# A change to a kernel

A Trainium2 kernel in raw Bass. Each change is traced through the code before it is run; then its result is given, and at the end why.

## The inputs

From the reference program:

~~~python
D_MODEL = 1024
BATCH = 1
SEQ = 1024
DEPTH = 1
RET_HEADS = 4
RET_DK = 128
RET_DV = 256
GLA_HEADS = 4
GLA_DK = 128
GLA_DV = 256
GLA_GATE_RANK = 16
GLA_GATE_NORMALIZER = 16.0
CHUNK = 128
N_BRANCHES = 2
N_EXPERTS = 16
EC_CAPACITY_FACTOR = 2
D_FF = 2816
ROPE_THETA = 10000.0
NORM_EPS = 1e-6
RET_QK = RET_HEADS * RET_DK
RET_V = RET_HEADS * RET_DV
GLA_QK = GLA_HEADS * GLA_DK
GLA_V = GLA_HEADS * GLA_DV
IN_SPLITS = (RET_QK, RET_QK, RET_V, RET_V,
             GLA_QK, GLA_QK, GLA_V, GLA_V, 2 * GLA_GATE_RANK,
             N_BRANCHES * D_MODEL)
D_IN = sum(IN_SPLITS)
kernel_name = 'hybrid_retention_gla_ec_moe_encoder'
_drawn_inputs = setup_inputs
def setup_inputs(seed: int = 0) -> dict:
    key = jax.random.key(seed)
    ks = jax.random.split(key, 24)
    L, D = DEPTH, D_MODEL
    f32 = jnp.float32
    def dense(k, shape, fan_in):
        return jax.random.normal(k, shape, f32) * fan_in ** -0.5
    def gain(k, shape):
        return 1.0 + 0.02 * jax.random.normal(k, shape, f32)
    gamma0 = 1.0 - 2.0 ** (-5.0 - np.arange(RET_HEADS))
    logit0 = jnp.asarray(np.log(gamma0) - np.log1p(-gamma0), f32)
    return {
        'x': jax.random.normal(ks[0], (BATCH, SEQ, D), f32),
        'positions': jnp.broadcast_to(jnp.arange(SEQ, dtype=jnp.int32), (BATCH, SEQ)),
        'norm_mix': gain(ks[1], (L, D)),
        'w_in': dense(ks[2], (L, D, D_IN), D),
        'ret_decay_fwd': logit0 + 0.05 * jax.random.normal(ks[3], (L, RET_HEADS), f32),
        'ret_decay_bwd': logit0 + 0.05 * jax.random.normal(ks[4], (L, RET_HEADS), f32),
        'ret_norm': gain(ks[5], (L, RET_V)),
        'gla_gate_w_fwd': dense(ks[6], (L, GLA_GATE_RANK, GLA_QK), GLA_GATE_RANK),
        'gla_gate_b_fwd': 0.1 * jax.random.normal(ks[7], (L, GLA_QK), f32),
        'gla_gate_w_bwd': dense(ks[8], (L, GLA_GATE_RANK, GLA_QK), GLA_GATE_RANK),
        'gla_gate_b_bwd': 0.1 * jax.random.normal(ks[9], (L, GLA_QK), f32),
        'gla_norm': gain(ks[10], (L, GLA_V)),
        'w_branch_ret': dense(ks[11], (L, RET_V, D), RET_V),
        'w_branch_gla': dense(ks[12], (L, GLA_V, D), GLA_V),
        'w_out': dense(ks[13], (L, D, D), D),
        'norm_ffn': gain(ks[14], (L, D)),
        'w_router': dense(ks[15], (L, D, N_EXPERTS), D),
        'w_gate': dense(ks[16], (L, N_EXPERTS, D, D_FF), D),
        'w_up': dense(ks[17], (L, N_EXPERTS, D, D_FF), D),
        'w_down': dense(ks[18], (L, N_EXPERTS, D_FF, D), D_FF),
        'norm_final': gain(ks[19], (D,)),
    }
def setup_inputs(seed=0):
    import zlib
    import numpy as np
    out = dict(_drawn_inputs(seed))
    spreads = {}
    factors = {'ret_norm': 5.868,
     'gla_gate_b_fwd': 4.179,
     'gla_gate_b_bwd': 4.279,
     'gla_norm': 6.069,
     'norm_ffn': 3.961,
     'norm_final': 2.833}
    for name, (base, spread) in spreads.items():
        noise = np.random.default_rng([zlib.crc32(name.encode()), seed]).standard_normal(out[name].shape)
        drawn = base * np.exp(spread * noise) if base else spread * noise
        out[name] = jnp.asarray(drawn.astype(out[name].dtype))
    for name, factor in factors.items():
        out[name] = (out[name] * factor).astype(out[name].dtype)
    return out
~~~

## The kernel

This version passes the check below. Parts that the changes do not touch are left out, as marked.

~~~python
import itertools
from contextlib import ExitStack
import numpy as np
import concourse.bass as bass
from concourse import mybir
ALU = mybir.AluOpType
ACT = mybir.ActivationFunctionType
F32 = mybir.dt.float32
F32R = mybir.dt.float32r
I32 = mybir.dt.int32
U32 = mybir.dt.uint32
AX_X = mybir.AxisListType.X
P = 128
SEQ = 1024
D = 1024
NT = SEQ // P
KC = D // P
HEADS = 4
DK = 128
# ... lines 20 to 25 left out
QK_SCALE = DK ** -0.5
# ... lines 27 to 31 left out
C_IDENT, C_AHEAD, C_BEHIND, C_ROW = 0, 128, 256, 384
C_UPTO, C_AFTER = 640, 768
C_INV_FREQ, C_COL, C_EPS, C_CHUNK, C_ONE = 896, 897, 899, 900, 901
N_CONST = 904
# ... lines 36 to 53 left out
class Chain:
# ... lines 55 to 58 left out
    def mark(self, ins):
        self.n += 1
        ins.then_inc(self.sem, 1)
# ... lines 62 to 72 left out
def product(nc, out, x, w, x_at, w_at, chunks=KC, start=True, stop=True):
    for kc in range(chunks):
        for xi, wi in ((0, 0), (0, 1), (1, 0)):
            last = nc.tensor.matmul(out, x_at(x[xi], kc), w_at(w[wi], kc),
                                    start=start and kc == 0 and (xi, wi) == (0, 0),
                                    stop=stop and kc == chunks - 1 and (xi, wi) == (1, 0))
    return last
def mixer(nc, sems, x_in, x, consts, norm_mix, w_in, decay, ret_norm, positions, gate_w, gate_b, gla_norm, w_branches,
          w_out, norm_ffn, w_router, cst, store, affinity, sums, x_mid, h_mid):
    HD, SLOTS, RAW = 2 * HEADS, 3, 2
# ... lines 83 to 88 stand in the diff
        return ((0, 0), (1, 0), (0, 1), (1, 1)) if hd == 0 else ((0, 0), (0, 1), (1, 0), (1, 1))
    def middle_of(hd):
        if hd + 1 < HD:
            fill = [("A", hd + 1, i) for i in range(4)]
        else:
            fill = [("R", 0, i) for i in range(4)]
        s = [("S", hd, i) for i in range(NT - 1)]
        z = [("Z", hd + 1, i) for i in range(4)]
        if hd == 0:
            return [fill[0], *s[0:2], fill[1], *s[2:4], fill[2], *s[4:7], fill[3]]
        if HEADS <= hd + 1 < HD:
            return [*s[0:2], fill[0], *s[2:4], fill[1], *s[4:6], z[0], fill[2], s[6], z[1], fill[3], *z[2:4]]
# ... lines 101 to 107 stand in the diff
            units += [("E", hd - 1, u) for u in range(16)]
            blocks += [("E", hd - 1, 0), ("B", hd, 0), ("B", hd, 1), ("E", hd - 1, 1)]
        else:
            blocks += [("B", hd, 0), ("B", hd, 1)]
        if hd + 1 < HD:
            units += [("A", hd + 1, i) for i in range(4)]
            blocks += [("A", hd + 1, 0), ("A", hd + 1, 1)]
        else:
            units += [("R", 0, u) for u in range(4)]
            blocks += [("R", 0, 0), ("R", 0, 1)]
        units += [("C", hd, i) for i in range(4)]
# ... lines 119 to 149 left out
    with ExitStack() as ctx:
        sb = lambda n, s, d=F32: ctx.enter_context(nc.sbuf_tensor(f"m_{n}", s, d))
        sem = lambda n: sems.enter_context(nc.semaphore(f"m_{n}"))
        psum = lambda n, s: ctx.enter_context(nc.psum_tensor(f"m_{n}", s, F32))
# ... lines 154 to 157 left out
        hT = [sb(f"hT{k}", [P, KC, SEQ], F32R) for k in range(2)]
        hT_at = nc.sbuf_base - 8 * KC * SEQ
        area = sb("area", [P, 20992])
        area_at = nc.sbuf_base - 4 * 20992
# ... lines 162 to 165 left out
        stage_at = nc.sbuf_base - 4 * 4 * HALF
# ... lines 167 to 169 left out
        gains = [sb(f"gain{b}", [P, KC]) for b in range(2)]
        mix_gain = sb("mix_gain", [P, KC])
        ffn_gain = sb("ffn_gain", [P, KC])
        router = sb("router", [P, KC, EXPERTS])
        stat = sb("stat", [P, 6, NT])
# ... lines 175 to 182 left out
        logit = sb("logit", [P, NT, EXPERTS])
        peak = sb("peak", [P, 3, NT])
        proj = [psum(f"proj{b}", [P, HALF]) for b in range(2)]
        work = [psum(f"work{b}", [P, HALF]) for b in range(2)]
        out = psum("out", [P, NT, DV])
# ... lines 188 to 195 stand in the diff
        tmp = at("tmp", area_at, 4096, [P, 2, SEQ])
        qd = at("qd", area_at, 6144, [P, 2, SEQ])
        kd = at("kd", area_at, 8192, [P, 2, SEQ])
        qw = at("qw", area_at, 10240, [P, 2, SEQ])
        kw = at("kw", area_at, 12288, [P, NT, 2, DK])
        o_n = at("o_n", area_at, 12288, [P, NT, DV])
        v_sb = at("v", area_at, 14336, [P, NT, DV])
        probs_ret = at("probs_ret", area_at, 4096, [P, NT, P])
        probs_gla = at("probs_gla", area_at, 6144, [P, NT, P])
        states = at("states", area_at, 17408, [P, 2, NT - 1, DV])
        oT = [at(f"oT{k}", area_at, 16384 + 2048 * k, [P, 2, SEQ], F32R) for k in range(2)]
        rows = at("rows", area_at, 7168, [P, HEADS, 2, P])
        dists = at("dists", area_at, 9216, [P, HEADS, P])
        x_sb = at("x", area_at, 12288, [P, NT, D])
# ... lines 210 to 220 left out
        ident = cst[:, C_IDENT:C_IDENT + P]
        const_in = sem("const_in")
        gain_in = sem("gain_in")
        ones_ready = sem("ones_ready")
# ... lines 225 to 233 left out
        x_normed = sem("x_normed")
        h_high = sem("h_high")
        proj_done = sem("proj_done")
        proj_taken = [sem(f"proj_taken{b}") for b in range(2)]
        work_done = sem("work_done")
# ... lines 239 to 257 left out
        r_in = [sem(f"r_in{j}") for j in range(KC)]
# ... lines 259 to 293 left out
        def proj_bank(u):
            return proj[nth_unit[u] % 2]
        def work_bank(u):
            if u[0] == "N":
                n = nth_work[u] % 6
                return work[n][:] if n < 2 else out[:, 2 * n - 4:2 * n - 2, :].rearrange("p a e -> p (a e)")
            return work[nth_work[u] % 2]
        def wait_proj(eng, u):
            eng.wait_ge(proj_done, nth_unit[u] + 1)
        def wait_work(eng, u):
            eng.wait_ge(work_done, nth_work[u] + 1)
        def wait_proj_taken(eng, u):
            eng.wait_ge(proj_taken[nth_unit[u] % 2], nth_unit[u] // 2 + 1)
        def wait_work_taken(eng, u):
            eng.wait_ge(work_taken[nth_work[u] % 2], nth_work[u] // 2 + 1)
        def proj_took(ins, u):
            ins.then_inc(proj_taken[nth_unit[u] % 2], 1)
        def work_took(ins, u):
            ins.then_inc(work_taken[nth_work[u] % 2], 1)
        def wait_slot_free(eng, n):
# ... lines 314 to 319 left out
            if kind == "A":
                last = max(k for k, (w, _) in enumerate(qk_order(hd)) if w == i)
                wait_proj(eng, ("A", hd, last))
# ... lines 323 to 326 left out
            elif kind == "L":
                wait_proj(eng, ("L", 0, 1))
# ... lines 329 to 352 left out
        def _(sp):
            w = w_in[0].rearrange("(c p) n -> p c n", p=P)
            def load(n):
                kind, hd, i = blocks[n]
                b, h = hd // HEADS, hd % HEADS
                if n >= RAW:
                    sp.wait_ge(w_split, n - RAW + 1)
# ... lines 360 to 365 left out
                elif kind == "O":
                    c = 1 if hd == 2 else 0
                    src = w_out[0][2 * P * i:2 * P * (i + 1), c * HALF:(c + 1) * HALF
                                   ].rearrange("(c p) n -> p c n", p=P)
                elif kind == "L":
                    src = w[:, :, GATE_A:GATE_A + RANKS]
                else:
                    if kind == "A":
                        c0 = ((RET_Q, GLA_Q)[b], (RET_K, GLA_K)[b])[i] + h * DK
                    elif kind == "C":
                        c0 = (RET_G, GLA_G)[b] + h * DV + i * P
                    else:
                        c0 = GATE_LOGITS + (D if kind == "G" else 0) + i * P
                    src = w[:, :, c0:c0 + P]
# ... lines 380 to 391 stand in the diff
            sp.dma_start(pos_i[:], positions.to_broadcast([P, SEQ])).then_inc(table_in, 16)
            for k in range(2):
                sp.dma_start(lg[:, k, :], decay[k].to_broadcast([P, HEADS])).then_inc(table_in, 16)
            for b, gain in enumerate((ret_norm, gla_norm)):
                sp.dma_start(gains[b][:], gain).then_inc(small_in, 16)
            sp.dma_start(router[:], w_router[0].rearrange("(c p) n -> p c n", p=P)).then_inc(small_in, 16)
            with nc.allow_non_contiguous_dma(reason="a column of gains"):
                sp.dma_start(ffn_gain[:], norm_ffn[0].rearrange("(c p) -> p c", p=P)).then_inc(small_in, 16)
            for n in range(2, len(blocks)):
                load(n)
            for t in range(NT):
                sp.wait_ge(mid_taken, NT + t + 1)
                sp.dma_start(x_mid[t * P:(t + 1) * P, :], x_t[:, t, :]).then_inc(x_stored, 16)
                sp.wait_ge(h_normed, t + 1)
                sp.dma_start(h_mid[t * P:(t + 1) * P, :], h2[:, t % 4]).then_inc(h_stored[t % 4], 16)
        @block.gpsimd
        def _(pool):
# ... lines 409 to 445 left out
            for u in range(16):
# ... lines 447 to 451 left out
                if u == 3:
                    pool.dma_start(gain_row[:], norm_ffn.to_broadcast([P, D])).then_inc(row_in, 16)
# ... lines 454 to 457 left out
        def _(act):
            chain = Chain(act, act_chain)
            split = itertools.count()
            def split_high():
                n = next(split)
                act.wait_ge(w_loaded[n % RAW], 16 * (n // RAW + 1))
                wait_slot_free(act, n)
                nc.scalar.activation(part_block(n, 0), raw_block(n), ACT.Copy).then_inc(w_high, 1)
            def square(t):
                act.wait_ge(x_in[t], 16)
                if t:
                    act.wait_ge(x_squared, t)
                nc.scalar.activation(junk[:], x_sb[:, t, :], ACT.Square, accum_out=stat[:, 0, t:t + 1]
                                     ).then_inc(x_squared, 1)
            def root(g):
# ... lines 473 to 485 stand in the diff
                at = slice(half * HALF, half * HALF + HALF)
                scale, h0 = 1.0 if w else QK_SCALE, DK // 2
                wait_proj(act, u)
                nc.scalar.activation(swapped_sb[0:h0, 2 * w + half, :], proj_bank(u)[h0:DK, :], ACT.Copy, scale=scale)
                nc.scalar.activation(swapped_sb[h0:DK, 2 * w + half, :], proj_bank(u)[0:h0, :], ACT.Copy, scale=scale
                                     ).then_inc(swapped, 1)
                proj_took(nc.scalar.activation((qd, kd)[w][:, 0, at], proj_bank(u)[:], ACT.Copy, scale=scale), u)
            def take_qk(hd, i):
                u = ("A", hd, i)
                w, half = qk_order(hd)[i]
                at = slice(half * HALF, half * HALF + HALF)
                scale = 1.0 if w else QK_SCALE
# ... lines 498 to 510 left out
            def take_rank(half):
                u = ("L", 0, half)
                wait_proj(act, u)
                nc.scalar.activation(low_stack[0:STACKED, half * HALF:(half + 1) * HALF], proj_bank(u)[0:STACKED, :],
                                     ACT.Copy).then_inc(low_high, 1)
# ... lines 516 to 534 left out
            def high_of_flip(hd, i):
# ... lines 536 to 538 left out
                nc.scalar.activation(oT[0][:, i // 2, at], lit_sb[:, n % 4], ACT.Copy).then_inc(o_high, 1)
            def take_keys(hd):
                for i in range(2):
# ... lines 542 to 544 left out
                    for k in range(2):
                        ins = nc.scalar.activation(kw[:, 4 * i:4 * i + 4, k, :], src, ACT.Copy,
                                                   scale=cols[:, hd, k:k + 1])
                    work_took(ins, u)
            def read_gate(hd, i):
# ... lines 550 to 553 left out
                ins = nc.scalar.activation(tmp[:, i // 2, (i % 2) * HALF:(i % 2) * HALF + HALF], work_bank(u)[:], ACT.Abs)
# ... lines 555 to 558 left out
                else:
                    ins.then_inc(z_read, 1)
            def exp_near(hd, k, of_keys):
# ... lines 562 to 566 left out
                else:
                    nc.scalar.activation(kd[:, k, :], tmp[:, k, :], ACT.Exp, scale=-1.0).then_inc(exp_done, 1)
# ... lines 569 to 573 left out
                    nc.scalar.activation(dec_gla[:, k, :],
                                         curve[:, k, :].rearrange("p (n i) -> p n i", i=P)[:, :, last], ACT.Exp)
                else:
                    nc.scalar.activation(tmp[:, k, :], tmp[:, k, :], ACT.Exp).then_inc(exp_done, 1)
            act.wait_ge(ones_ready, 1)
# ... lines 579 to 611 stand in the diff
            nc.scalar.activation(lt[:, 0], lt[:, 0], ACT.Ln, bias=1.0).then_inc(act_tables, 1)
            take_rank(0)
            take_first_qk(2)
            split_high()
            split_high()
            take_first_qk(3)
# ... lines 618 to 620 left out
            nc.scalar.activation(dec_ret[:], lt[:, 3], ACT.Exp, scale=float(P))
            for k in range(2):
                nc.scalar.activation(cols[:, :, k], lt[:, 3, k, :], ACT.Exp, scale=cst[:, C_COL + k:C_COL + k + 1])
            for h in range(HEADS):
                for k in range(2):
                    ins = nc.scalar.activation(rows[:, h, k, :], cst[:, C_ROW + k * P:C_ROW + (k + 1) * P], ACT.Exp,
                                               scale=lt[:, 3, k, h:h + 1])
            ins.then_inc(act_tables, 1)
# ... lines 629 to 695 left out
            def high_of_merged(i):
                act.wait_ge(gated, i + 1)
                at = slice((i % 2) * HALF, (i % 2) * HALF + HALF)
                nc.scalar.activation(mT[0][:, i // 2, at], gla_sum[:, i % 4], ACT.Copy).then_inc(m_high, 1)
# ... lines 700 to 706 left out
            def square_mid(t, c):
# ... lines 708 to 710 left out
                nc.scalar.activation(lit_sb[:, 0], x_t[:, t, c * HALF:(c + 1) * HALF], ACT.Square,
                                     accum_out=stat[:, c, t:t + 1]).then_inc(mid_squared, 1)
# ... lines 713 to 718 left out
            def root_mid(g):
                act.wait_ge(mid_meaned, g + 1)
                at = slice(*MID_GROUPS[g])
                nc.scalar.activation(stat[:, 2, at], stat[:, 3, at], ACT.Sqrt).then_inc(mid_rooted, 1)
# ... lines 723 to 734 left out
            def exp_of(part):
                act.wait_ge(shifted, part + 1)
                nc.scalar.activation(logit[:, SOFT[part], :], logit[:, SOFT[part], :], ACT.Exp).then_inc(exped, 1)
# ... lines 738 to 754 left out
            for b in range(2):
                u = ("T", 0, b)
                wait_work(act, u)
                nc.scalar.activation(affinity[32 * b:32 * b + EXPERTS, :], work_bank(u)[0:EXPERTS, :], ACT.Copy)
        @block.vector
        def _(dve):
            chain = Chain(dve, dve_chain)
            split = itertools.count()
            def split_low():
                n = next(split)
                dve.wait_ge(w_high, n + 1)
                nc.vector.tensor_tensor(part_block(n, 1), raw_block(n), part_block(n, 0), ALU.subtract
                                        ).then_inc(w_split, 1)
            def root_of_x(g):
                at = slice(*GROUPS[g])
                dve.wait_ge(x_squared, GROUPS[g][1])
                nc.vector.tensor_scalar(stat[:, 3, at], stat[:, 0, at], 1.0 / D, EPS, ALU.mult, ALU.add
# ... lines 772 to 787 stand in the diff
                for half in range(2):
                    wait_proj_taken(dve, ("A", 0, qk_order(0).index((w, half))))
                nc.vector.tensor_tensor(dst, dst, curve[:, 0, :], ALU.mult)
                chain.link(nc.vector.tensor_tensor(other, other, curve[:, 1, :], ALU.mult))
                nc.vector.tensor_tensor(dst, dst, other, ALU.add).then_inc(roped, 2)
            def rope(hd, i):
                u = ("A", hd, i)
                w, half = qk_order(hd)[i]
                at = slice(half * HALF, half * HALF + HALF)
                dst = (qd, kd)[w][:, 0, at]
                dve.wait_ge(swapped, 4 * hd + i + 1)
                proj_took(nc.vector.scalar_tensor_tensor(out=dst, in0=proj_bank(u)[:], scalar=1.0 if w else QK_SCALE,
# ... lines 800 to 819 left out
            def take_scores(hd, part):
# ... lines 821 to 830 left out
                for i in (2 * part, 2 * part + 1):
# ... lines 832 to 834 left out
                    for k, c in enumerate((C_UPTO, C_AFTER)):
                        mask = cst[:, c:c + P].bitcast(U32).unsqueeze(1).to_broadcast([P, 2, P])
                        ins = nc.vector.copy_predicated(probs_of(hd)[:, 2 * i:2 * i + 2, :], mask, src[:, :, k, :])
# ... lines 838 to 855 left out
            def sum_gate(k):
                one = cst[:, C_ONE:C_ONE + 1].to_broadcast([P, P])
                for n in range(NT):
                    to, of = curve[:, k, n * P:(n + 1) * P], tmp[:, k, n * P:(n + 1) * P]
                    if k:
                        to, of = to[:, ::-1], of[:, ::-1]
                    ins = nc.vector.tensor_tensor_scan(to, one, of, 0.0, ALU.mult, ALU.add)
                chain.mark(ins)
            def middle(k):
                chain.wait()
                mid = P // 2 if k == 0 else P // 2 - 1
                nc.vector.tensor_tensor(diff(k), cum(k), cum(k)[:, :, mid:mid + 1].to_broadcast([P, NT, P]),
                                        ALU.subtract).then_inc(diff_done, 1)
            def weigh_near(hd, k):
                dve.wait_ge(exp_done, 4 * (hd - HEADS) + k + 1)
                last = P - 1 if k == 0 else 0
                nc.vector.tensor_tensor(diff(k), cum(k)[:, :, last:last + 1].to_broadcast([P, NT, P]), cum(k),
                                        ALU.subtract).then_inc(diff_done, 1)
# ... lines 874 to 879 left out
            def weigh_rows(hd):
# ... lines 881 to 883 left out
                for k in range(2):
                    ins = nc.vector.tensor_tensor(qw[:, k, :].rearrange("p (n i) -> p n i", i=P),
                                                  qd[:, 0, :].rearrange("p (n i) -> p n i", i=P),
                                                  rows[:, hd:hd + 1, k, :].to_broadcast([P, NT, P]), ALU.mult)
                ins.then_inc(q_weighted, 1)
# ... lines 889 to 905 left out
            def head_norm(hd):
                dve.wait_ge(rooted, hd + 1)
                inverse_root(nc, chain, small[:, 2, :], small[:, 1, :], small[:, 0, :], small[:, 3, :])
                for n in range(NT):
                    if is_ret(hd):
                        ins = nc.vector.tensor_scalar(o_n[:, n, :], out[:, n, :], mv[:, n, 0:1], small[:, 2, n:n + 1],
                                                      ALU.subtract, ALU.mult)
                    else:
                        ins = nc.vector.tensor_scalar(o_n[:, n, :], out[:, n, :], small[:, 2, n:n + 1], None, ALU.mult)
                    if n % 2:
                        ins.then_inc(out_normed, 1)
# ... lines 917 to 949 left out
            def low_of_merged(i):
                at = (slice(None), i // 2, slice((i % 2) * HALF, (i % 2) * HALF + HALF))
                dve.wait_ge(m_high, i + 1)
                nc.vector.tensor_tensor(mT[1][at], gla_sum[:, i % 4], mT[0][at], ALU.subtract).then_inc(m_split, 1)
# ... lines 954 to 976 left out
            def decay_rates():
                chain.link(nc.vector.tensor_scalar(lt[:, 1], lg[:], 0.0, None, ALU.min))
                dve.wait_ge(act_tables, 1)
                chain.link(nc.vector.tensor_tensor(lt[:, 3], lt[:, 1], lt[:, 0], ALU.subtract))
                for h in range(HEADS):
                    chain.link(nc.vector.tensor_scalar(dists[:, h, :], cst[:, C_AHEAD:C_AHEAD + P], lt[:, 3, 0, h:h + 1],
                                                       None, ALU.mult))
                    ins = nc.vector.scalar_tensor_tensor(out=dists[:, h, :], in0=cst[:, C_BEHIND:C_BEHIND + P],
                                                         scalar=lt[:, 3, 1, h:h + 1], in1=dists[:, h, :],
                                                         op0=ALU.mult, op1=ALU.add)
                ins.then_inc(tables_done, 1)
            def low_of_rank(half):
                u = ("L", 0, half)
                dve.wait_ge(low_high, half + 1)
                at = (slice(RANKS, 2 * RANKS), slice(half * HALF, (half + 1) * HALF))
                proj_took(nc.vector.tensor_tensor(low_stack[at], proj_bank(u)[RANKS:2 * RANKS, :], low_stack[at],
# ... lines 993 to 1023 stand in the diff
            split_low()
            decay_rates()
            split_low()
            low_of_rank(1)
# ... lines 1028 to 1035 left out
            nc.vector.tensor_scalar(low_stack[STACKED:P, :], whole_rows[STACKED:P, :].to_broadcast([P - STACKED, SEQ]),
# ... lines 1037 to 1179 left out
            def share_of_sum(part):
                at, n = SOFT[part], SOFT[part].stop - SOFT[part].start
                dve.wait_ge(exped, part + 1)
# ... lines 1183 to 1207 left out
        def _(pe):
            def part(b):
                pe.wait_ge(w_split, nth_block[b] + 1)
                return w_part[slot_of[nth_block[b]]]
            def begin_proj(u):
                n = nth_unit[u]
                if n >= 2:
                    pe.wait_ge(proj_taken[n % 2], n // 2)
                return proj[n % 2]
            def begin_work(u):
                n, behind = nth_work[u], 6 if u[0] == "N" else 2
                if n >= behind:
                    pe.wait_ge(work_taken[n % 2], (n - behind) // 2 + 1)
# ... lines 1221 to 1278 stand in the diff
                product(nc, dst[0:STACKED, :], w, hT, lambda a, kc: a[:, kc * STACKED:(kc + 1) * STACKED],
                        lambda a, kc: a[:, kc, half * HALF:(half + 1) * HALF]).then_inc(proj_done, 1)
            def project_v(hd, t):
                lower, upper = part(("B", hd, 0)), part(("B", hd, 1))
                if hd and t % 2 == 0:
                    pe.wait_ge(out_normed, 4 * (hd - 1) + t // 2 + 1)
                for kb, w in enumerate((lower, upper)):
                    last = product(nc, out[:, t, :], hT, w, lambda a, kc: a[:, 4 * kb + kc, t * P:(t + 1) * P],
                                   lambda a, kc: a[:, kc * DV:(kc + 1) * DV], chunks=4, start=kb == 0, stop=kb == 1)
                last.then_inc(v_done, 1)
            def branch(hd, i):
                u, e, half, j = ("E", hd, i), i // 8, (i % 8) // 4, i % 4
                w, dst = part(("E", hd, e)), begin_proj(u)
                if i in (0, 4):
                    pe.wait_ge(lit_used, nth_lit["C", hd, 2 + half] + 1)
                product(nc, dst[:], w, oT, lambda a, kc: a[:, kc * HALF + j * P:kc * HALF + (j + 1) * P],
                        lambda a, kc: a[:, kc, half * HALF:(half + 1) * HALF], chunks=2).then_inc(proj_done, 1)
            def turn_keys(hd, i):
# ... lines 1297 to 1309 left out
                last.then_inc(work_done, 1)
            def score(hd, i):
# ... lines 1312 to 1324 left out
                last.then_inc(work_done, 1)
            def state(hd, i):
# ... lines 1327 to 1334 left out
                last.then_inc(work_done, 1)
# ... lines 1336 to 1351 left out
            def turn_gate(hd, i):
                k, half, h = i // 2, i % 2, hd - HEADS
                if hd == HEADS:
                    if i == 0:
                        pe.wait_ge(gates_split, 2)
                    wait_proj_taken(pe, ("L", 0, half))
                nc.tensor.matmul(begin_work(("Z", hd, i))[:], gate_stack[k][:, h * DK:(h + 1) * DK],
                                 low_stack[:, half * HALF:(half + 1) * HALF], start=True, stop=True).then_inc(work_done, 1)
            def flip(hd, i):
                e, half = i // 2, i % 2
                pe.wait_ge(out_normed, 4 * hd + 2 * half + 2)
                dst = begin_work(("F", hd, i))
                for n in range(4):
                    last = nc.tensor.transpose(dst[:, n * P:(n + 1) * P], o_n[:, 4 * half + n, e * P:(e + 1) * P], ident)
# ... lines 1366 to 1379 stand in the diff
                    for t in range(6):
                        branch(hd - 1, 2 * t)
                        branch(hd - 1, 2 * t + 1)
                        if t:
                            project_v(hd, t - 1)
# ... lines 1385 to 1456 left out
            def turn_mid(t, c):
# ... lines 1458 to 1460 left out
                for n in range(4):
                    kc = 4 * c + n
                    last = nc.tensor.transpose(dst[:, n * P:(n + 1) * P], x_t[:, t, kc * P:(kc + 1) * P], ident)
                last.then_inc(work_done, 1)
# ... lines 1465 to 1504 left out
            turn_shares(0, range(4)).then_inc(work_done, 1)
# ... lines 1506 to 1509 left out
            turn_shares(1, (6, 7)).then_inc(work_done, 1)
    return stored
def experts(nc, sems, mid_stored, affinity, store, cst, x_mid, h_mid, w_gate, w_up, w_down, norm_final, out):
    WIDE = (1024, 1024, 768)
    FIRST = (0, 1024, 2048)
    TILES = len(WIDE)
    BLOCKS = [w // P for w in WIDE]
    RAW, PARTS, AHEAD = 9, 4, 3
    SLOT = 2 * D
# ... lines 1519 to 1521 left out
        at, found = 0, []
# ... lines 1523 to 1527 left out
    for kind, i in (("gate", 0), ("up", 0), ("gate", 1), ("up", 1), ("down", 0), ("gate", 2), ("up", 2),
                    ("down", 1), ("down", 2)):
# ... lines 1530 to 1533 left out
    for k, (kind, i, _, _) in enumerate(order):
# ... lines 1535 to 1539 left out
    def size(k):
        kind, i, _, n = order[k]
# ... lines 1542 to 1544 left out
    with ExitStack() as ctx:
        sb = lambda n, s, d=F32: ctx.enter_context(nc.sbuf_tensor(f"e_{n}", s, d))
        sem = lambda n: sems.enter_context(nc.semaphore(f"e_{n}"))
        psum = lambda n, s: ctx.enter_context(nc.psum_tensor(f"e_{n}", s, F32))
        raw = [sb(f"raw{s}", [P, SLOT]) for s in range(RAW)]
        part = [[sb(f"part{s}{k}", [P, SLOT], F32R) for k in range(2)] for s in range(PARTS)]
# ... lines 1551 to 1568 left out
        stat = sb("stat", [P, 5, NT + 1])
# ... lines 1570 to 1574 left out
        gate_ps = psum("gate_ps", [P, 2, 512])
# ... lines 1576 to 1616 left out
        gain_in = sem("gain_in")
# ... lines 1618 to 1626 left out
        ident = cst[:, C_IDENT:C_IDENT + P]
# ... lines 1628 to 1637 left out
        def _(sp):
            def load(e, k):
# ... lines 1640 to 1649 left out
                sp.dma_start(dst, src).then_inc(raw_in[k % RAW], 16)
            for s, n in mid_stored:
                sp.wait_ge(s, n)
            for k in range(RAW):
                load(0, k)
            def body(e, last):
                for k in range(UNITS - RAW if last else UNITS):
                    sp.wait_ge(w_split, UNITS * e + k + 1)
                    load(e + (k + RAW) // UNITS, (k + RAW) % UNITS)
                if last:
                    for m in range(1, NT // 2):
                        sp.wait_ge(w_split, UNITS * LAST + UNITS - RAW + m)
# ... lines 1662 to 1664 left out
            sp.wait_ge(gathered, 16)
            loop(sp, body)
            for t in range(EARLY, NT):
                sp.wait_ge(normed, t + 1)
                sp.dma_start(out[0, t * P:(t + 1) * P, :], x_tile(t)).then_inc(out_stored, 16)
            sp.wait_ge(out_stored, 16 * (NT - EARLY))
        @block.gpsimd
        def _(pool):
# ... lines 1673 to 1687 left out
            def body(e, last):
                if last:
# ... lines 1690 to 1692 left out
                    pool.dma_start(gain_row[:], norm_final.unsqueeze(0).to_broadcast([P, D])).then_inc(gain_in, 16)
# ... lines 1694 to 1719 left out
        def _(act):
            act.sem_inc(y_taken, 1)
            act.sem_inc(silu_done, 1)
            def split_high(e, k):
                n = UNITS * e + k
                act.wait_ge(raw_in[k % RAW], 16 * (UNITS // RAW) * e + 16 * (k // RAW + 1))
                act.wait_ge(unit_done, n + 1)
                nc.scalar.activation(part[k % PARTS][0][:, 0:size(k)], raw[k % RAW][:, 0:size(k)], ACT.Copy
                                     ).then_inc(w_high, 1)
            def x_part(e, u):
                act.wait_ge(x_turned, 2 * e + u + 1)
                nc.scalar.activation(xgT[0][:, 4 * u:4 * u + 4, :], turn[u][:], ACT.Copy).then_inc(x_high, 1)
# ... lines 1732 to 1735 left out
            nc.scalar.activation(pair[SECOND:ROWS, 0, :], top[SECOND:ROWS, ::-1], ACT.Copy).then_inc(chosen, 1)
# ... lines 1737 to 1747 left out
            def root(g):
                first, end = END_GROUPS[g]
                act.wait_ge(meaned, g + 1)
                nc.scalar.activation(stat[:, 1, first:end], stat[:, 3, first:end], ACT.Sqrt).then_inc(rooted, 1)
            def body(e, last):
                for p in range(UNITS):
                    for i in range(TILES):
                        if p == ends["gate", i] + 1:
                            act.wait_ge(unit_done, PARTS + UNITS * e + p)
                            act.wait_ge(act_done, TILES * e + i + 1)
                            nc.scalar.activation(columns(silu, i), bank(gate_ps, i), ACT.Silu).then_inc(silu_done, 1)
                        if p == ends["up", i] + 4:
                            for g in range(GROUPS):
                                n = group_blocks(i, g)
                                act.wait_ge(act_turned, GROUPS * (TILES * e + i) + g + 1)
                                nc.scalar.activation(actT[i % 2][0][:, 4 * g:4 * g + n, :], turn[g][:, 0:n, :],
                                                     ACT.Copy).then_inc(act_high, 1)
# ... lines 1765 to 1792 left out
                nc.scalar.activation(y_sb[:].rearrange("p (h n) -> p h n", h=2), y_ps[:], ACT.Copy,
                                     scale=weight_now[:, 0:1]).then_inc(y_taken, 1)
            loop(act, body)
        @block.vector
        def _(dve):
            chain = Chain(dve, dve_chain)
            dve.sem_inc(act_done, 1)
            def split_low(e, k):
                dve.wait_ge(w_high, UNITS * e + k + 1)
                nc.vector.tensor_tensor(part[k % PARTS][1][:, 0:size(k)], raw[k % RAW][:, 0:size(k)],
                                        part[k % PARTS][0][:, 0:size(k)], ALU.subtract).then_inc(w_split, 1)
            def x_part(e, u):
                dve.wait_ge(x_high, 2 * e + u + 1)
                nc.vector.tensor_tensor(xgT[1][:, 4 * u:4 * u + 4, :], turn[u][:], xgT[0][:, 4 * u:4 * u + 4, :],
                                        ALU.subtract).then_inc(x_split, 1)
# ... lines 1808 to 1846 left out
            def norm_row(t):
                if t == 0:
                    dve.wait_ge(gain_in, 16)
# ... lines 1850 to 1911 left out
        def _(pe):
# ... lines 1913 to 1915 left out
            for of in range(2):
                last = nc.tensor.transpose(turn[0][:, of, 0:ROWS], pair[:, of, :], ident[0:ROWS, 0:ROWS])
            last.then_inc(lists_turned, 1)
            def turn_x(e):
                pe.wait_ge(gathered, 16 * e + 16)
                for u in range(2):
                    for c in range(4):
# ... lines 1923 to 1928 stand in the diff
                pe.wait_ge(act_done, 1 + TILES * e + i + 1)
                if i == 0:
                    pe.wait_ge(x_split, 2 * e + 2)
                else:
                    pe.wait_ge(act_split, GROUPS * (TILES * e + i))
                for g in range(GROUPS):
                    for c in range(group_blocks(i, g)):
                        b = 4 * g + c
                        last = nc.tensor.transpose(turn[g][:, c, :], act_sb[:, b * P:(b + 1) * P], ident)
                    last.then_inc(act_turned, 1)
            def body(e, last):
                for k, (kind, i, c0, n) in enumerate(order):
# ... lines 1941 to 1947 left out
                    if kind == "down":
# ... lines 1949 to 1952 left out
                        for j in range(n):
                            c = c0 + j
                            for xi, wi in ((0, 0), (0, 1), (1, 0)):
                                for half in range(2):
                                    ins = nc.tensor.matmul(
# ... lines 1958 to 1961 left out
                    else:
# ... lines 1963 to 1977 left out
                        for m, (kc, j, xi, wi) in enumerate(turns):
                            if first_x and xi and not turns[m - 1][2]:
                                pe.wait_ge(x_split, 2 * e + 1)
                            for half in range(2):
                                ins = nc.tensor.matmul(
# ... lines 1983 to 1985 left out
                    ins.then_inc(unit_done, 1)
            loop(pe, body)
def build_encoder(nc, x, positions, consts, norm_mix, w_in, decay_fwd, decay_bwd, ret_norm, gate_w_fwd, gate_b_fwd,
# ... lines 1989 to 1993 left out
    with ExitStack() as sems, nc.sbuf_tensor("cst", [P, N_CONST], F32) as cst, \
            nc.sbuf_tensor("store", [P, SEQ], F32) as store:
        x_in = [sems.enter_context(nc.semaphore(f"x_in{t}")) for t in range(NT)]
        affinity = store[0:32 + EXPERTS, 0:SEQ // 2]
        stored = mixer(nc, sems, x_in, x, consts, norm_mix, w_in, (decay_fwd, decay_bwd), ret_norm, positions,
                       (gate_w_fwd, gate_w_bwd), (gate_b_fwd, gate_b_bwd), gla_norm, (w_branch_ret, w_branch_gla),
                       w_out, norm_ffn, w_router, cst, store, affinity, sums, x_mid, h_mid)
        experts(nc, sems, stored, affinity, store, cst, x_mid, h_mid, w_gate, w_up, w_down, norm_final, out)
# ... lines 2002 to 2020 left out
~~~

## The check

Each version is built for the chip and then run in the instruction-level simulator with its race detector on. The run must end, and the outputs must be finite and agree with the reference within bounds. A version can fail by a data race, a semaphore race, a deadlock, NaN or inf, wrong values, a read of memory that it has not written, or a refusal by the build. The simulator fills memory that was never written with NaN and refuses most reads of bytes that still belong to an earlier tile.

## Change 1, to the kernel above

~~~diff
--- before.py
+++ after.py
@@ -83,6 +83,7 @@
     GROUPS = ((0, 1), (1, 2), (2, 4), (4, 6), (6, NT))
     MID_GROUPS = ((0, 2), (2, 4), (4, 6), (6, 7), (7, 8))
     HALF = SEQ // 2
+    TURNED, PAIR = 4, 2 * P
     def is_ret(hd):
         return hd < HEADS
     def qk_order(hd):
@@ -101,7 +102,7 @@
         return [*s[0:2], fill[0], *s[2:4], fill[1], *s[4:6], fill[2], s[6], fill[3]]
     blocks = [("A", 0, 0), ("A", 0, 1), ("L", 0, 0)]
     FIRST = [("A", 0, 0), ("A", 0, 1), ("L", 0, 0), ("A", 0, 2), ("A", 0, 3), ("L", 0, 1)]
-    units = [("M", 0, 0), ("M", 0, 1)] + FIRST
+    units = list(FIRST)
     works = [("N", 0, u) for u in range(2 * NT)]
     for hd in range(HD):
         if hd:
@@ -188,8 +189,8 @@
         def at(n, base, first, shape, d=F32):
             return nc.alloc_sbuf_tensor_at(f"m_{n}", shape, d, offset=base + 4 * first)
         w_part.append([at(f"w_part{SLOTS}{k}", stage_at, 1024 * k, [P, 1024], F32R) for k in range(2)])
-        mix_row = at("mix_row", stage_at, 0, [P, D])
-        ones = at("ones", area_at, 5120, [P, 1])
+        diag = at("diag", stage_at, 0, [P, TURNED, P])
+        ones = at("ones", area_at, 5120, [P, P])
         qk_raw = at("qk_raw", area_at, 0, [P, 2, SEQ])
         swapped_sb = at("swapped", area_at, 0, [P, 4, HALF])
         curve = at("curve", area_at, 2048, [P, 2, SEQ])
@@ -380,12 +381,12 @@
                 dst = w_raw[n % RAW][:, 0:block_width(n)].rearrange("p (c n) -> p c n", c=src.shape[1])
                 with nc.allow_non_contiguous_dma(reason="128-byte rows of the gate's low rank"):
                     sp.dma_start(dst, src).then_inc(w_loaded[n % RAW], 16)
-            with nc.allow_non_contiguous_dma(reason="a column of gains"):
-                sp.dma_start(mix_gain[:], norm_mix).then_inc(gain_in, 16)
-            sp.dma_start(cst[:, 0:P], consts[:, 0:P]).then_inc(gain_in, 16)
             for t in range(NT):
                 sp.dma_start(x_sb[:, t, :], x[0, t * P:(t + 1) * P, :]).then_inc(x_in[t], 16)
-                if t == 3:
+                if t == 1:
+                    sp.dma_start(cst[:, 0:P], consts[:, 0:P]).then_inc(gain_in, 16)
+                    with nc.allow_non_contiguous_dma(reason="a column of gains"):
+                        sp.dma_start(mix_gain[:], norm_mix).then_inc(gain_in, 16)
                     load(0)
                     load(1)
             sp.dma_start(cst[:, P:N_CONST], consts[:, P:N_CONST]).then_inc(const_in, 16)
@@ -473,13 +474,13 @@
                 act.wait_ge(x_meaned, g + 1)
                 at = slice(*GROUPS[g])
                 nc.scalar.activation(stat[:, 1, at], stat[:, 3, at], ACT.Sqrt).then_inc(x_rooted, 1)
-            def h_high_of(t):
-                for half in range(2):
-                    u = ("N", 0, 2 * t + half)
+            def h_high_of(m):
+                for kc in range(KC):
+                    u = ("N", 0, 4 * m + kc // 2)
                     wait_work(act, u)
-                    nc.scalar.activation(hT[0][:, 4 * half:4 * half + 4, t * P:(t + 1) * P],
-                                         work_bank(u)[:].rearrange("p (c n) -> p c n", n=P), ACT.Copy
-                                         ).then_inc(h_high, 1)
+                    at = (kc % 2) * PAIR
+                    nc.scalar.activation(hT[0][:, kc, m * PAIR:(m + 1) * PAIR], work_bank(u)[:, at:at + PAIR], ACT.Copy,
+                                         scale=mix_gain[:, kc:kc + 1]).then_inc(h_high, 1)
             def take_first_qk(i):
                 u = ("A", 0, i)
                 w, half = qk_order(0)[i]
@@ -579,33 +580,27 @@
             nc.scalar.activation(small[:, 0, 0:1], ones[:, 0:1], ACT.Sqrt)
             square(0)
             root(0)
-            for u in (("M", 0, 0), ("M", 0, 1)):
-                wait_proj(act, u)
-                proj_took(nc.scalar.activation(mix_row[:, u[2] * HALF:(u[2] + 1) * HALF], proj_bank(u)[:], ACT.Copy), u)
             square(1)
+            split_high()
             root(1)
+            split_high()
+            act.wait_ge(gain_in, 32)
+            h_high_of(0)
             square(2)
-            h_high_of(0)
             square(3)
             root(2)
             h_high_of(1)
-            split_high()
-            split_high()
-            h_high_of(2)
-            h_high_of(3)
             square(4)
             square(5)
             root(3)
             split_high()
+            take_first_qk(0)
             square(6)
             square(7)
-            h_high_of(4)
             root(4)
-            h_high_of(5)
-            take_first_qk(0)
-            h_high_of(6)
-            h_high_of(7)
             take_first_qk(1)
+            h_high_of(2)
+            h_high_of(3)
             act.wait_ge(table_in, 48)
             chain.link(nc.scalar.activation(lt[:, 0], lg[:], ACT.Abs))
             chain.link(nc.scalar.activation(lt[:, 0], lt[:, 0], ACT.Exp, scale=-1.0))
@@ -772,16 +767,22 @@
                                         ).then_inc(x_meaned, 1)
                 dve.wait_ge(x_rooted, g + 1)
                 inverse_root(nc, chain, stat[:, 2, at], stat[:, 1, at], stat[:, 3, at], stat[:, 4, at])
-            def norm_x(t):
-                nc.vector.scalar_tensor_tensor(out=x_sb[:, t, :], in0=x_sb[:, t, :], scalar=stat[:, 2, t:t + 1],
-                                               in1=mix_row[:], op0=ALU.mult, op1=ALU.mult).then_inc(x_normed, 1)
-            def h_low_of(t):
-                for half in range(2):
-                    u = ("N", 0, 2 * t + half)
-                    dve.wait_ge(h_high, 2 * t + half + 1)
-                    at = (slice(None), slice(4 * half, 4 * half + 4), slice(t * P, (t + 1) * P))
-                    work_took(nc.vector.tensor_tensor(hT[1][at], work_bank(u)[:].rearrange("p (c n) -> p c n", n=P),
-                                                      hT[0][at], ALU.subtract), u)
+            def scale_x(t):
+                if t < TURNED:
+                    to, of = diag[:, t, :], ident
+                else:
+                    to = of = x_sb[:, t, :]
+                nc.vector.tensor_scalar(to, of, stat[:, 2, t:t + 1], None, ALU.mult).then_inc(x_normed, 1)
+            def h_low_of(m):
+                for kc in range(KC):
+                    u = ("N", 0, 4 * m + kc // 2)
+                    dve.wait_ge(h_high, 8 * m + 2 * (kc // 2) + 2)
+                    at, of = (slice(None), kc, slice(m * PAIR, (m + 1) * PAIR)), (kc % 2) * PAIR
+                    ins = nc.vector.scalar_tensor_tensor(out=hT[1][at], in0=work_bank(u)[:, of:of + PAIR],
+                                                         scalar=mix_gain[:, kc:kc + 1], in1=hT[0][at],
+                                                         op0=ALU.mult, op1=ALU.subtract)
+                    if kc % 2:
+                        work_took(ins, u)
             def rope_first(w):
                 dst = (qd, kd)[w][:, 0, :]
                 other = swapped_sb[:, 2 * w:2 * w + 2, :].rearrange("p a n -> p (a n)")
@@ -993,31 +994,26 @@
                                                   ALU.subtract), u)
             nc.vector.memset(ones[:], 1.0).then_inc(ones_ready, 1)
             root_of_x(0)
-            for u in (("M", 0, 0), ("M", 0, 1)):
-                wait_proj_taken(dve, u)
-            norm_x(0)
+            dve.wait_ge(gain_in, 32)
+            scale_x(0)
             root_of_x(1)
-            norm_x(1)
+            scale_x(1)
+            split_low()
             h_low_of(0)
+            split_low()
             root_of_x(2)
-            norm_x(2)
-            norm_x(3)
+            scale_x(2)
+            scale_x(3)
+            h_low_of(1)
+            root_of_x(3)
+            scale_x(4)
+            scale_x(5)
             split_low()
-            h_low_of(1)
+            root_of_x(4)
+            scale_x(6)
+            scale_x(7)
             h_low_of(2)
             h_low_of(3)
-            root_of_x(3)
-            norm_x(4)
-            norm_x(5)
-            split_low()
-            split_low()
-            h_low_of(4)
-            root_of_x(4)
-            norm_x(6)
-            h_low_of(5)
-            norm_x(7)
-            h_low_of(6)
-            h_low_of(7)
             whole_turns()
             low_of_rank(0)
             take_turns(first, second)
@@ -1221,58 +1217,37 @@
                 return work_bank(u)
             def turn_x(t):
                 pe.wait_ge(x_normed, t + 1)
-                for half in range(2):
-                    dst = begin_work(("N", 0, 2 * t + half))
-                    for c in range(4):
-                        kc = 4 * half + c
-                        last = nc.tensor.transpose(dst[:, c * P:(c + 1) * P], x_sb[:, t, kc * P:(kc + 1) * P], ident)
-                    last.then_inc(work_done, 1)
-            def project(u, b, half, meanwhile=()):
+                for kc in range(KC):
+                    u = ("N", 0, 4 * (t // 2) + kc // 2)
+                    dst = begin_work(u) if t % 2 == 0 and kc % 2 == 0 else work_bank(u)
+                    at = (kc % 2) * PAIR + (t % 2) * P
+                    x_of = x_sb[:, t, kc * P:(kc + 1) * P]
+                    if t < TURNED:
+                        last = nc.tensor.matmul(dst[:, at:at + P], x_of, diag[:, t, :], start=True, stop=True)
+                    else:
+                        last = nc.tensor.transpose(dst[:, at:at + P], x_of, ident)
+                    if t % 2 and kc % 2:
+                        last.then_inc(work_done, 1)
+            def project(u, b, half):
                 w, dst = part(b), begin_proj(u)
-                if not meanwhile:
-                    product(nc, dst[:], w, hT, lambda a, kc: a[:, kc * P:(kc + 1) * P],
-                            lambda a, kc: a[:, kc, half * HALF:(half + 1) * HALF]).then_inc(proj_done, 1)
-                    return
-                for i, t in enumerate(meanwhile):
-                    last = product(nc, dst[:], w, hT, lambda a, kc: a[:, (4 * i + kc) * P:(4 * i + kc + 1) * P],
-                                   lambda a, kc: a[:, 4 * i + kc, half * HALF:(half + 1) * HALF], chunks=4,
-                                   start=i == 0, stop=i == 1)
-                    if i == 1:
-                        last.then_inc(proj_done, 1)
-                    turn_x(t)
-            def project_first():
-                w, dst = part(("A", 0, 0)), begin_proj(("A", 0, 0))
-                pe.wait_ge(h_high, 8)
+                product(nc, dst[:], w, hT, lambda a, kc: a[:, kc * P:(kc + 1) * P],
+                        lambda a, kc: a[:, kc, half * HALF:(half + 1) * HALF]).then_inc(proj_done, 1)
+            def project_pair(i, m):
+                u, at = ("A", 0, i), (m % 2) * PAIR
+                w = part(("A", 0, qk_order(0)[i][0]))
+                dst = proj_bank(u) if m % 2 else begin_proj(u)
                 for kc in range(KC):
-                    for wi in range(2):
-                        nc.tensor.matmul(dst[:], w[wi][:, kc * P:(kc + 1) * P], hT[0][:, kc, 0:HALF],
-                                         start=(kc, wi) == (0, 0), stop=False)
-                turn_x(4)
-                for t in range(6, 8):
-                    wait_work_taken(pe, ("N", 0, t))
-                for kc in range(KC):
-                    last = nc.tensor.matmul(dst[:], w[0][:, kc * P:(kc + 1) * P], hT[1][:, kc, 0:HALF], start=False,
-                                            stop=kc == KC - 1)
-                last.then_inc(proj_done, 1)
-                turn_x(5)
-            def spread_gain():
-                pe.wait_ge(gain_in, 32)
-                for half in range(2):
-                    dst = begin_proj(("M", 0, half))
-                    for c in range(4):
-                        kc = 4 * half + c
-                        last = nc.tensor.matmul(dst[:, c * P:(c + 1) * P], mix_gain[:, kc:kc + 1].to_broadcast([P, P]),
-                                                ident, start=True, stop=True)
+                    if kc % 2 == 0:
+                        wait_work_taken(pe, ("N", 0, 4 * m + kc // 2))
+                    for wi, hi in ((0, 0), (0, 1), (1, 0)):
+                        last = nc.tensor.matmul(dst[:, at:at + PAIR], w[wi][:, kc * P:(kc + 1) * P],
+                                                hT[hi][:, kc, m * PAIR:(m + 1) * PAIR],
+                                                start=(kc, wi, hi) == (0, 0, 0), stop=(kc, wi, hi) == (KC - 1, 1, 0))
+                if m % 2:
                     last.then_inc(proj_done, 1)
             def project_qk(hd, i):
                 w, half = qk_order(hd)[i]
-                if (hd, i) == (0, 0):
-                    project_first()
-                    return
-                if hd == 0:
-                    wait_work_taken(pe, ("N", 0, 8 * half + 6))
-                    wait_work_taken(pe, ("N", 0, 8 * half + 7))
-                project(("A", hd, i), ("A", hd, w), half, (6, 7) if (hd, i) == (0, 1) else ())
+                project(("A", hd, i), ("A", hd, w), half)
             def project_low(half):
                 u = ("L", 0, half)
                 w, dst = part(("L", 0, 0)), begin_proj(u)
@@ -1366,14 +1341,26 @@
                 last.then_inc(work_done, 1)
             def project_lit(u):
                 project(u, (u[0], u[1], u[2] // 2), u[2] % 2)
-            spread_gain()
-            for t in range(4):
-                turn_x(t)
-            for kind, _, i in FIRST:
-                if kind == "L":
-                    project_low(i)
-                else:
-                    project_qk(0, i)
+            def idle_products(count, of):
+                for _ in range(count):
+                    nc.tensor.matmul(proj[0][:, 0:P], of[:], of[:], start=True, stop=True)
+            pe.wait_ge(ones_ready, 1)
+            idle_products(18, ones)
+            pe.wait_ge(gain_in, 32)
+            for m in range(2):
+                turn_x(2 * m)
+                turn_x(2 * m + 1)
+                for i in range(2):
+                    project_pair(i, m)
+            turn_x(4)
+            turn_x(5)
+            project_low(0)
+            turn_x(6)
+            turn_x(7)
+            for m in range(2, 4):
+                project_pair(2, m)
+            project_qk(0, 3)
+            project_low(1)
             for hd in range(HD):
                 nxt = hd + 1
                 if hd:
@@ -1923,6 +1910,8 @@
                         kc = 4 * u + c
                         last = nc.tensor.transpose(turn[u][:, c, :], xg[:, kc * P:(kc + 1) * P], ident)
                     last.then_inc(x_turned, 1)
+            for _ in range(16):
+                nc.tensor.matmul(gate_ps[:, 0, 0:P], ident, ident, start=True, stop=True)
             pe.wait_ge(lists_taken, 2)
             turn_x(0)
             def turn_act(e, i):
~~~

### Trace

1. Hunks, in order.
- Constants: `TURNED, PAIR = 4, 256`.
- `units` loses both "M" units, so `nth_unit` drops by 2: A0=0, A1=1, L0=2, A2=3, A3=4, L1=5.
- `mix_row` becomes `diag` [P,4,128] at `stage_at`; `ones` grows to [P,128] at area word 5120.
- SP: the `cst[:, 0:P]` and `mix_gain` loads (`gain_in`), `load(0)`, `load(1)` move to `t == 1`.
- ACT `h_high_of(m)`: 8 scaled copies per token pair, `h_high` 8 per call.
- ACT order rewritten; new `wait_ge(gain_in, 32)`.
- DVE `scale_x`, `h_low_of(m)`: `diag`, `x_sb`, `hT[1]`, `x_normed`, `work_taken`.
- DVE order rewritten.
- PE `turn_x` fills four N units per pair; `project_pair` is new; `project_qk` loses its `hd == 0` waits; `spread_gain` goes.
- PE order; 18 idle matmuls into `proj[0]`.
- Experts: 16 idle matmuls into `gate_ps[:, 0, 0:P]`.

2. Values. `matmul(dst, x_of, diag[:, t, :])` gives x_ofᵀ·diag, [feature, token], with column j scaled by token j's inverse root. `diag[:, t, :]` is `ident` times the per-partition `stat[:, 2, t]`. The gain now sits on the feature partition, `mix_gain[:, kc]`, applied in ACT (high) and in DVE as `in0*gain − hT[0]` (low). The removed `spread_gain` used `mix_gain[:, kc]` for features kc·128+p, the same layout. Tiles 4..7 are scaled in place and then transposed. Both paths give the normed h.

3. N banks. Unit 4m+kc//2 holds columns (kc%2)·256+(t%2)·128, all 512 filled per pair. Banks are n%6: m=0 uses 0,1,2,3; m=1 uses 4,5,0,1; m=2 uses 2,3,4,5; m=3 uses 0,1,2,3. Several `start=True` matmuls share a bank. The Trainium skill, "PSUM — Partial Sum Buffer", states that such a start clears bits, not data, so single matmuls in disjoint columns survive. In `project_pair` the groups of one bank run one after another, m even completed before m odd starts, so no open sum is broken.

4. Counts. `work_done` rises on t odd, kc odd: 4 per pair, 16 in all, in unit order, on the last matmul into each bank. `work_took` fires on kc odd: once per unit, 8 per parity, as before. `h_high` now totals 32 instead of 16; both printed waiters are changed or removed. DVE waits `8m+2(kc//2)+2`, meaning ACT has finished both halves of the bank, so ACT and DVE never share it. `begin_work` at n=6 waits `work_taken[0] ≥ 1` (unit 0, bank 0), at n=15 `work_taken[1] ≥ 5` (unit 9, bank 3). Correct banks.

5. Deadlock, walked by hand.
- PE turn 0,1 needs `x_normed` 2: DVE needs ACT root(0), root(1). ACT's first `split_high` precedes root(1) and needs only load(0). Fine.
- `project_pair(0,0)` needs `w_split` 1 and units 0..3 taken: DVE `split_low`, `h_low_of(0)`, after ACT `h_high_of(0)`. `project_pair(1,0)` needs `w_split` 2, next on DVE.
- turn 2,3 needs root(2), which follows `h_high_of(0)`. Then `h_high_of(1)`, `h_low_of(1)`, both pairs; `proj_done` reaches 1 (A0, `proj[0]`), then 2 (A1, `proj[1]`).
- turn 4,5 needs root(3), and units 2..5 taken. Met.
- `project_low(0)` (n=2) needs `w_split` 3 and `proj_taken[0]` 1: the third `split_high`, then `take_first_qk(0)`, neither waiting on later PE work. load(2) waits `w_split ≥ 1`.
- turn 6,7 needs root(4), and at n=14,15 units 8,9 taken: ACT `h_high_of(2)` needs only turn 5. Met.
- `project_pair(2,2)` (n=3) needs `proj_taken[1]` 1: `take_first_qk(1)`, ahead of `h_high_of(2)`.
- `project_qk(0,3)` (n=4) needs L0 taken by `low_of_rank(0)` after `take_rank(0)`, in unchanged order.
No cycle appears in the printed lines.

6. Removed waits of `project_qk`. `project_low(0)` reads `hT[:, :, 0:512]`; `project_pair(·,1)` waited units 4..7 earlier on PE. `project_qk(0,3)` and `project_low(1)` read the upper half after `project_pair(2,3)` waited units 12..15. A DVE take follows the `h_high` wait, so `hT[0]` is covered too. `qk_order(0)[2]` is (0,1): block A0, upper half, matching m=2,3.

7. Is `stat[:, 2, t]` read by `scale_x` too early on DVE? The Trainium skill, "VectorE: DVE Perf Modes", warns that a per-partition scalar just written by the previous DVE op is read stale without a semaphore. The body of `inverse_root` is left out; it receives `chain`, and the scalar read directly after it keeps the position `norm_x` had.

8. `x_sb` readers. For t<4 PE reads raw `x_sb` after `x_normed`, which follows `x_squared`, which follows `x_in[t]`. For t≥4 the in-place write follows `wait_ge(x_squared, GROUPS[g][1])`. `ident` and `mix_gain` are read after `gain_in ≥ 32` on ACT, DVE and PE; two DMAs give exactly 32.

9. `diag` aliasing. It covers words 0..511 of `stage_at`, the high part of `w_part[3]`. DVE writes each slice before PE's `x_normed` wait. Does a `split_high` hit slot 3 while PE still reads `diag[:, 3]`? `slot_of` is left out. If blocks 0..2 used it, the old `mix_row`, live through `norm_x(7)`, would have been overwritten, so they do not. The fourth split comes after `h_high_of(1)` on ACT, which waited `work_done` 8, the end of turn 3. Closed.

10. `ones` now spans words 5120..5247, inside `tmp` (4096..6143), exactly the start of `tmp[:, 1]`. PE reads it 18 times after `ones_ready`. Who writes there next? `whole_turns`, `take_turns` and the GpSimd body are left out. DVE reaches those after `h_low_of(3)`, ordered behind `work_done`, which rises on matmuls issued after the idle ones; the Trainium skill, "TensorE: Matmul & The Clock Gate", states that matmuls end in program order. The `pos_i` DMA, if it went into these bytes, would be unordered; its placement is not printed. The old one-word `ones`, read by ACT, already occupied word 5120.

11. Idle matmuls into `proj[0][:, 0:P]`. The next access is `project_pair(0,0)` on PE with `start=True`, in program order; no other engine reads `proj[0]` before `proj_done` 1. Operands are fp32 SBUF, memset to 1.0, finite.

12. Experts idle matmuls. They write `gate_ps[:, 0, 0:128]` before `wait_ge(lists_taken, 2)`. `gate_ps` is its own tensor of two whole banks. The printed ACT read is the Silu, behind `unit_done`. Whether the selection code uses `gate_ps` as scratch at that moment lies in left-out lines. The gate product's start flags are also left out; the loop rewrites the bank for every expert, so set bits are its normal starting state.

13. Legality. ACT Copy with a pointer scale from PSUM has the form of `take_keys`. The `scalar_tensor_tensor` has one PSUM input, and its SBUF input and pointer scalar start at partition 0. It reads and writes F32R as the old subtraction did. The `diag` matmul is fp32 on both sides, N=128. No allocation grows.

14. Weighing. No printed line yields a race, cycle, bad count or wrong index. The riskiest new access is PE's read of `diag` under `w_part[3]`, closed by `wait_work` in `h_high_of(1)` ahead of the fourth `split_high`. Remaining doubt lies in unseen users of the enlarged `ones` bytes and of `gate_ps`, either of which would show as a data race. The forecast is a pass.

Verdict before the run: it passes the check (chance of passing: 72 in 100).

### Result

The version passed the check. It also gave the right result on a Trainium2 chip.

## Why change 1 passed

A near version failed with a data race:

~~~text
PsumBankConflict: PSUM bank conflict (core 0): DVE READ(m_work0) and the earlier Activation READ(m_work0) both use PSUM bank 2, partitions 0-31, and nothing orders them: the earlier instruction is Activation instruction #9 and engine DVE is only synchronized with Activation instructions through #8.
Prior Instruction I-764 : ACT Activation wait:S[m_work_done]>=1 out=[dt.float32r@m_hT0_set+1024:[[8192, 128], [1, 256]]] in=[dt.float32@m_work0_set+256:[[512, 128], [1, 256]], 0, dt.float32@m_mix_gain_set+1:[[8, 128], [1, 1]], 0] func=ActivationFunctionType.Copy  update:S[m_h_high]++1
[cut]
~~~

From that version to this one:

~~~diff
--- before.py
+++ after.py
@@ -777,5 +777,5 @@
                 for kc in range(KC):
                     u = ("N", 0, 4 * m + kc // 2)
-                    dve.wait_ge(h_high, 8 * m + kc + 1)
+                    dve.wait_ge(h_high, 8 * m + 2 * (kc // 2) + 2)
                     at, of = (slice(None), kc, slice(m * PAIR, (m + 1) * PAIR)), (kc % 2) * PAIR
                     ins = nc.vector.scalar_tensor_tensor(out=hT[1][at], in0=work_bank(u)[:, of:of + PAIR],
~~~

The pass rests on the wait in `h_low_of`. The change puts two `kc` halves of 256 columns into one PSUM bank per N unit. ACT reads both halves in `h_high_of` and DVE reads both in `h_low_of`. The Trainium skill, "PSUM — Partial Sum Buffer", states that two engines on one bank × quadrant collide, reads against reads included, even at disjoint columns. The message applies the same rule.

`dve.wait_ge(h_high, 8 * m + 2 * (kc // 2) + 2)` gives 2, 2, 4, 4, 6, 6, 8, 8 for m=0. DVE therefore enters a bank only after ACT has finished both halves.

The near version waited `8 * m + kc + 1`. That is 1 at kc=0, which covers only ACT's first half. The message names the second half: I-764 reads `m_work0_set+256` with `m_mix_gain_set+1`, which is kc=1. It is Activation instruction #9, and DVE is synchronized only through #8. The DVE READ(m_work0) is likely the kc=0 `scalar_tensor_tensor` on columns 0..255; its text is cut. At odd kc the two formulas give the same value.

In the kernel before the change one ACT copy read the whole bank, so `2 * t + half + 1` was enough.

The trace in hindsight. The forecast was right. Step 4 decided it: `8m+2(kc//2)+2` keeps DVE off a bank until ACT has finished both halves.

No step on the counts is false. Step 13's "No allocation grows" is wrong as written: `ones` grows from [P, 1] to [P, P], as steps 1 and 10 say; only the reserved SBUF stays the same, since `ones` lies inside `area`.

Step 14 ranked the `diag` alias as the riskiest access; the only recorded failure lies at the wait closed in step 4. Steps 7 (`inverse_root`), 9 (`slot_of`), 10 (writers under `ones`) and 12 (`gate_ps` users, start flags) rested on left-out lines. Step 9 inferred the slots of blocks 0..2 from the old `mix_row`. The run reported nothing at these places, which settles them for the check; the separate chip run gave the right result.

To carry over. When a change splits one engine's read of a PSUM bank into several instructions and a second engine reads the same bank × quadrant, check that every one of those instructions on that bank × quadrant is ordered against the second engine's read, as here by a wait that counts up to the last of them, not merely to the columns it needs.
